# Two-layer model: latent attention, gated convolution, window pooling and gated feed-forward blocks

A Trainium2 kernel in Tile, and a series of changes to it. Each change is traced through the code, then its result is given.

The list `stream` names every weight tile in order of use: `fetch` loads one by DMA into a `raw` slot, `prepare` splits it into `hi` and `lo` parts, and `weights` hands out the next while preparing ahead. Each product with a `stream` weight is three matmuls (`mm3`) into PSUM banks, six of them rotating under tag `ps`, with `aux` and `conv` as two single banks. Layer one runs a gated convolution, whose taps are queued in `work` and `pe_work`, beside eight attention heads. Layer two replaces that mixer by banded pooling, and each layer ends in a gated feed-forward block. The SBUF pools `p_m`, `p_xg`, `p_a` and `p_g` open and close by phase, and the framework derives all waits and slot reuse from the tiles that instructions read and write.

## The inputs

The reference program's inputs, by name, type and shape:

~~~text
x: float32 [1, 512, 1024]
positions: int32 [1, 512]
norm_mix_e: float32 [1, 1024]
w_in: float32 [1, 1024, 1696]
conv_w: float32 [1, 31, 512]
conv_b: float32 [1, 512]
conv_ln_g: float32 [1, 512]
conv_ln_b: float32 [1, 512]
q_norm_g: float32 [1, 384]
w_uq: float32 [1, 384, 768]
kv_norm_g: float32 [1, 256]
w_ukv: float32 [1, 256, 1024]
w_out: float32 [1, 1024, 1024]
norm_mix_o: float32 [1, 1024]
pool_w: float32 [1, 4, 256, 256]
pool_scale: float32 [1, 1024]
norm_ffn: float32 [2, 1024]
w_up: float32 [2, 1024, 5632]
ffn_conv_w: float32 [2, 3, 2816]
ffn_conv_b: float32 [2, 2816]
w_down: float32 [2, 2816, 1024]
final_norm: float32 [1024]
~~~

## The kernel

This version passes the check below.

~~~python
import math
from contextlib import ExitStack
import concourse.bass as bass
import concourse.tile as tile
from concourse import mybir
from concourse._compat import with_exitstack
F32 = mybir.dt.float32
F32R = mybir.dt.float32r
I32 = mybir.dt.int32
AF = mybir.ActivationFunctionType
ALU = mybir.AluOpType
AX = mybir.AxisListType
P = 128
S = 512
DM = 1024
KD = DM // P
DFF = 2816
NF = DFF // P
HEADS = 8
CW = 31
EPS = 1e-6
SCALE = 1.0 / math.sqrt(96.0)
NEG = -3.0e36
WINDOWS = (2, 4, 8, 16)
BIG = 1.5 * 2.0**23
HUGE = 1.5 * 2.0**34
TURN_LIMIT = 0.4999999
RSQRT_MAGIC = float(0x5F3759DF)
C_NE, C_CB, C_LG, C_LB, C_QG, C_KG, C_NO, C_PS, C_NF, C_FN = 0, 8, 12, 16, 20, 23, 25, 33, 41, 57
C_CW = 65
C_FW = C_CW + CW * 4
C_FB = C_FW + 2 * 3 * NF
N_COL = C_FB + 2 * NF
WARM = 40
PE_TAPS = 16
W_PAD, T_PAD, R_PAD = 48, 80, 184
GLU, LAT, BLK, END = 3, 4, 2, 0
@with_exitstack
def kernel_body(
    ctx: ExitStack,
    tc: tile.TileContext,
    xT: bass.AP,
    pos: bass.AP,
    cols: bass.AP,
    w_in0: bass.AP,
    w_in1: bass.AP,
    w_uq: bass.AP,
    w_ukv: bass.AP,
    w_out: bass.AP,
    pool_w: bass.AP,
    w_up: bass.AP,
    w_down: bass.AP,
    turns: bass.AP,
    squares: bass.AP,
    mask: bass.AP,
    bands: bass.AP,
    out: bass.AP,
):
    nc = tc.nc
    act, dve, pool, pe = nc.scalar, nc.vector, nc.gpsimd, nc.tensor
    p_c = ctx.enter_context(tc.tile_pool(name="consts", bufs=1))
    p_x = ctx.enter_context(tc.tile_pool(name="resid", bufs=KD))
    p_w = ctx.enter_context(tc.tile_pool(name="weights", bufs=3))
    p_t = ctx.enter_context(tc.tile_pool(name="temps", bufs=8))
    p_s = ctx.enter_context(tc.tile_pool(name="small", bufs=16))
    p_d = ctx.enter_context(tc.tile_pool(name="bounce", bufs=1, space=bass.MemoryType.DRAM))
    p_ps = ctx.enter_context(tc.tile_pool(name="psum", bufs=6, space=bass.MemoryType.PSUM))
    count = [0]
    def uid(s):
        count[0] += 1
        return f"{s}{count[0]}"
    def bank():
        return p_ps.tile([P, S], F32, tag="ps", name=uid("ps"))
    def aux(tag="aux"):
        return p_ps.tile([P, S], F32, tag=tag, bufs=1, name=uid(tag))
    def temp():
        return p_t.tile([P, 2 + S], F32, tag="t", name=uid("t"))[:, :S]
    def small(n=4, dt=F32):
        return p_s.tile([P, 8], dt, tag=f"s{dt}", name=uid("s"))[:, :n]
    def split(dst, src):
        i = act.copy(dst[0], src)
        dve.tensor_tensor(dst[1], src, dst[0].bitcast(F32), op=ALU.subtract)
        return i
    def split_scaled(dst, src, scale):
        act.activation(dst[0], src, AF.Copy, scale=scale)
        dve.scalar_tensor_tensor(
            dst[1], src, scale, dst[0].bitcast(F32), op0=ALU.mult, op1=ALU.subtract
        )
    def mm3(ps, a, b, start, stop):
        pe.matmul(ps, a[0], b[0], start=start, stop=False)
        pe.matmul(ps, a[0], b[1], start=False, stop=False)
        pe.matmul(ps, a[1], b[0], start=False, stop=stop)
    def pair(t, lo=0, hi=S):
        if isinstance(t, tuple):
            return t[0][:, lo:hi], t[1][:, lo:hi]
        return t[:, 0, lo:hi], t[:, 1, lo:hi]
    def halves(pl, tag, n, bufs):
        hl = [[pl.tile([P, S], F32R, tag=tag + i, bufs=bufs, name=uid(tag + i)) for _ in range(n)]
              for i in "hl"]
        return list(zip(*hl))
    def part(w, i, n=P):
        return w[0][:, i * n : (i + 1) * n], w[1][:, i * n : (i + 1) * n]
    def rows_of(t, a, b):
        return t[a:b, 0, :], t[a:b, 1, :]
    stream = (
        [(w_in0[k], 512) for k in range(KD)]
        + [(w_in1[m], 1024) for m in (4, 5, 6, 7, 8, 9, 0, 1, 2, 3)]
        + [(w_uq[0], 768), (w_ukv[0], 1024), (w_ukv[1], 1024)]
        + [(w_uq[i], 768) for i in (1, 2, 3)]
        + [(w_out[i], 1024) for i in (0, 1, 2, 4, 5, 6, 3, 7)]
    )
    for l in range(2):
        if l:
            stream += [(pool_w[i], 1024) for i in range(2)]
        stream += [(w_up[2 * NF * l + i], 1024) for i in range(2 * NF)]
        stream += [(w_down[NF * l + i], 1024) for i in range(NF)]
    raws, ready = [], []
    p_w.tile([P, W_PAD], F32, tag="pad", bufs=1, name="w_pad")
    given = [0]
    def fetch():
        src, n = stream[len(raws)]
        raw = p_w.tile([P, 1024], F32, tag="raw", name=uid("raw"))[:, :n]
        nc.sync.dma_start(raw, src)
        raws.append(raw)
    def prepare():
        i = len(ready)
        if i == len(raws):
            fetch()
        n = stream[i][1]
        hi = p_w.tile([P, 1024], F32R, tag="hi", name=uid("hi"))[:, :n]
        lo = p_w.tile([P, 1024], F32R, tag="lo", name=uid("lo"))[:, :n]
        copied = split((hi, lo), raws[i])
        raws[i] = None
        ready.append((hi, lo))
        return copied
    def weights(ahead=1):
        given[0] += 1
        while len(ready) < min(given[0] + ahead, len(stream)):
            prepare()
        w = ready[given[0] - 1]
        ready[given[0] - 1] = None
        return w
    idle = p_c.tile([P, P], mybir.dt.bfloat16, name="idle")
    dve.memset(idle, 0.0)
    p_t.tile([P, T_PAD], F32, tag="pad", bufs=1, name="t_pad")
    misc = p_s.tile([P, 24], F32, tag="misc", bufs=1, name="misc")
    spare, floor, q_scale = misc[:, 0:1], misc[:, 4:8], misc[:, 8:12]
    mv = misc[:, 12:20].rearrange("p (a b) -> p a b", b=2)
    dve.memset(spare, 1.0)
    act.activation(spare, spare, AF.Copy)
    ps = bank()
    for _ in range(WARM):
        pe.matmul(ps[:, :P], idle, idle, start=True, stop=True)
    col = p_c.tile([P, N_COL], F32, name="col")
    nc.sync.dma_start(col[:, :C_CW], cols[:, :C_CW])
    def c(i):
        return col[:, i : i + 1]
    sq = p_c.tile([P, 3, P], F32, name="sq")
    ident, ones, fold_kr = sq[:, 0, :], sq[:, 1, :], sq[:, 2, :]
    causal = p_c.tile([P, S], F32, name="causal")
    held = []
    def behind(i):
        held[:] = [i]
    def rsqrt(v, n=4):
        t, y, w = small(n, I32), small(n), small(n)
        dve.tensor_scalar(t, v.bitcast(I32), 1, None, op0=ALU.logical_shift_right)
        dve.tensor_scalar(
            y.bitcast(I32), t, -1.0, RSQRT_MAGIC, op0=ALU.mult, op1=ALU.add
        )
        for _ in range(3):
            dve.tensor_tensor(w, y, y, op=ALU.mult)
            dve.scalar_tensor_tensor(w, w, -0.5, v, op0=ALU.mult, op1=ALU.mult)
            last = dve.scalar_tensor_tensor(y, w, 1.5, y, op0=ALU.add, op1=ALU.mult)
        behind(last)
        return y
    class Squares:
        def __init__(self, n, engine=None):
            self.n, self.parts, self.engine = n, [], engine or pool
        def add(self, src, last=False):
            t = p_t.tile([P, S], F32, tag="sqr", bufs=3, name=uid("sqr"))
            act.activation(t, src, AF.Square)
            if self.parts and not last:
                self.engine.tensor_tensor(self.parts[0], self.parts[0], t, op=ALU.add)
            else:
                self.parts.append(t)
    def rstd(stats, blocks=range(4), floor=None, keep=None):
        ps = aux()
        nb = len(blocks)
        v = small(nb * len(stats))
        for k, st in enumerate(stats):
            for i, b in enumerate(blocks):
                at = 2 * (nb * k + i)
                for n, t in enumerate(st.parts):
                    pe.matmul(
                        ps[:, at : at + 2], t[:, b * P : (b + 1) * P], ones[:, 0:2],
                        start=n == 0, stop=n == len(st.parts) - 1,
                    )
            cols_of = ps[:, 2 * nb * k : 2 * nb * (k + 1) : 2]
            vk = v[:, nb * k : nb * (k + 1)]
            if floor is None:
                dve.tensor_scalar(vk, cols_of, 1.0 / st.n, EPS, op0=ALU.mult, op1=ALU.add)
            else:
                dve.scalar_tensor_tensor(
                    vk, cols_of, 1.0 / st.n, floor, op0=ALU.mult, op1=ALU.add
                )
        if keep is not None:
            dve.tensor_scalar(keep, v, EPS, None, op0=ALU.mult)
        return rsqrt(v, nb * len(stats))
    def spread_bank(r, blocks=2, tag="aux"):
        ps = aux(tag)
        for i in range(blocks):
            d = p_t.tile([P, P], F32, tag="diag", bufs=3, name=uid("d"))
            dve.tensor_scalar(d, ident, r[:, i : i + 1], None, op0=ALU.mult)
            pe.matmul(ps[:, i * P : (i + 1) * P], ones, d, start=True, stop=True)
        return ps[:, : blocks * P]
    def spread(r, dst):
        act.copy(dst, spread_bank(r, 4))
    def rows_tile():
        return p_t.tile([P, S], F32, tag="rows", bufs=2, name=uid("rows"))
    p_pad = tc.alloc_tile_pool(name="pad", bufs=1, side="right")
    p_pad.tile([P, R_PAD], F32, name="pad")
    p_m = tc.alloc_tile_pool(name="mixer", bufs=1, side="left", reuse_waits="tile")
    p_xg = tc.alloc_tile_pool(name="xg0", bufs=KD, side="right", reuse_waits="tile")
    def xg_tiles(pl):
        return halves(pl, "xg", KD, KD)
    x = []
    xg = xg_tiles(p_xg)
    stat = Squares(DM)
    for k in range(KD):
        xk = p_x.tile([P, S], F32, tag="x", name=uid("x"))
        nc.sync.dma_start(xk, xT[k * P : (k + 1) * P, :])
        x.append(xk)
        fetch()
        if k < 3:
            opened = prepare()
        split_scaled(pair(xg[k]), xk, c(C_NE + k))
    nc.sync.dma_start(sq, squares)
    nc.sync.dma_start(col[:, C_CW:], cols[:, C_CW:])
    pos_i = p_t.tile([P, 64], I32, tag="rope_i", bufs=1, name="pos_i")
    nc.sync.dma_start(pos_i, pos)
    dig = p_t.tile([P, 6], F32, tag="rope_d", bufs=1, name="dig")
    nc.sync.dma_start(dig, turns)
    nc.sync.dma_start(causal, mask)
    ah = p_t.tile([P, 64], F32R, tag="rope_h", bufs=1, name="ah")
    rt = temp().rearrange("p (j t) -> p j t", t=64)
    pr, rd = (
        p_m.tile([P, 2, S], F32, tag="k", bufs=2, name=uid("rope"))
        .rearrange("p a b -> p (a b)")[:, :640].rearrange("p (j t) -> p j t", t=64)
        for _ in range(2)
    )
    ang, al, yt, yc, rr = (rt[:, i, :] for i in range(5))
    trig = rt[:, 5:8, :]
    ctab = [p_m.tile([P, S], F32, name=f"ctab{e}") for e in range(2)]
    ktab = p_m.tile([P, S], F32, tag="q", bufs=3, name="ktab")
    def fold(v, r, m):
        dve.tensor_scalar(r, v, m, -m, op0=ALU.add, op1=ALU.add)
        dve.tensor_tensor(v, v, r, op=ALU.subtract)
    def rotary():
        dve.tensor_copy(yt, pos_i)
        dve.tensor_scalar(ang, yt, dig[:, 0:1], None, op0=ALU.mult)
        dve.tensor_copy(ah, ang)
        dve.tensor_tensor(al, ang, ah.bitcast(F32), op=ALU.subtract)
        for j in range(5):
            d = dig[:, 1 + j : 2 + j]
            dve.tensor_scalar(pr[:, 2 * j, :], ah.bitcast(F32), d, None, op0=ALU.mult)
            dve.tensor_scalar(pr[:, 2 * j + 1, :], al, d, None, op0=ALU.mult)
        fold(pr, rd, HUGE)
        fold(pr, rd, BIG)
        dve.tensor_reduce(yt, pr.rearrange("p j t -> p t j"), axis=AX.X, op=ALU.add)
        fold(yt, rr, BIG)
        dve.tensor_scalar(yc, yt, 0.25, None, op0=ALU.add)
        fold(yc, rr, BIG)
        for v in (yt, yc):
            dve.tensor_scalar(v, v, -TURN_LIMIT, TURN_LIMIT, op0=ALU.max, op1=ALU.min)
        for i, (v, s) in enumerate(((yc, 1.0), (yt, -1.0), (yt, 1.0))):
            act.activation(trig[:, i, :], v, AF.Sin, scale=s * 2.0 * math.pi)
        bounce = p_d.tile([64, S], F32, name="rope_rows")
        for g, i in enumerate((0, 0, 1, 2)):
            nc.sync.dma_start(
                bounce[g * 16 : (g + 1) * 16, :].rearrange("f (b t) -> (f b) t", b=8),
                trig[:, i, :],
            )
        pool.memset(ctab[0][0:64, :], 1.0)
        pool.memset(ctab[1][64:128, :], 1.0)
        nc.sync.dma_start(ctab[0][64:128, :], bounce)
        nc.sync.dma_start(ctab[1][0:64, :], bounce)
        nc.sync.dma_start(ktab[0:64, :], bounce)
        nc.sync.dma_start(ktab[64:128, :], bounce)
    with tc.issue_after(opened.ins):
        for k in range(KD):
            stat.add(x[k])
    acc4 = [bank() for _ in range(4)]
    for k in range(KD):
        w = weights(2)
        for m in range(4):
            mm3(acc4[m], part(w, m), pair(xg[k]), k == 0, k == KD - 1)
        if k == 5:
            r0 = rstd([stat], keep=floor)
    rows0 = rows_tile()
    spread(r0, rows0)
    rotary()
    def project():
        w = weights()
        ps = bank()
        for k in range(KD):
            mm3(ps, part(w, k), pair(xg[k]), k == 0, k == KD - 1)
        return ps
    u, ys, work, pe_work = [], [], [], []
    def conv(m):
        cw = C_CW + CW * m
        side = p_m.tile([P, S], F32, tag="side", bufs=4, name=uid("side"))
        ys.append(side)
        st = {}
        def open_acc():
            st["acc"] = aux("conv")
            act.activation(
                st["acc"], u[m][:, CW - 1 : CW - 1 + S], AF.Identity,
                bias=c(C_CB + m), scale=c(cw + CW - 1),
            )
        def pe_tap(j):
            if j == 0:
                st["acc"] = aux()
            d = p_m.tile([P, P], F32, tag="tapped", bufs=4, name=uid("tap"))
            pool.tensor_scalar(d, ident, c(cw + j), None, op0=ALU.mult)
            pe.matmul(st["acc"], d, u[m][:, j : j + S], start=j == 0, stop=j == PE_TAPS - 1)
        def tap(j):
            while m == 3 and pe_work:
                pe_work.pop(0)()
            if not st:
                open_acc()
            i = dve.scalar_tensor_tensor(
                st["acc"], u[m][:, j : j + S], c(cw + j), st["acc"],
                op0=ALU.mult, op1=ALU.add,
            )
            if held:
                tc.add_manual_dep(
                    i.ins, held.pop().ins.name,
                    mybir.DependencyInfo(
                        mybir.DependencyClass.NoSync, mybir.DependencyReason.DATA
                    ),
                    reason="background",
                )
        def close():
            bias = c(C_CB + m) if m == 3 else 0.0
            act.activation(side, st["acc"], AF.Identity, bias=bias, scale=1.0)
        n_pe = PE_TAPS if m == 3 else 0
        pe_work.extend((lambda j=j: pe_tap(j)) for j in range(n_pe))
        work.extend((lambda j=j: tap(j)) for j in range(n_pe, CW if m == 3 else CW - 1))
        work.append(close)
    def pump(nd, np_=0):
        for _ in range(min(np_, len(pe_work))):
            pe_work.pop(0)()
        for _ in range(min(nd, len(work))):
            work.pop(0)()
    def glu(ps_a, ps_g):
        t = temp()
        dve.tensor_tensor(t, ps_g, rows0, op=ALU.mult)
        s = temp()
        act.activation(s, t, AF.Sigmoid)
        if len(u) == 3:
            act.activation(spare, s[:, 0:1], AF.Exp)
        dve.tensor_tensor(s, s, rows0, op=ALU.mult)
        ut = p_m.tile([P, 640], F32, tag="u", bufs=4, name=uid("u"))[:, : CW - 1 + S]
        pool.memset(ut[:, : CW - 1], 0.0)
        dve.tensor_tensor(ut[:, CW - 1 :], ps_a, s, op=ALU.mult)
        u.append(ut)
        conv(len(u) - 1)
    def s4():
        return p_m.tile([P, 2, S], F32R, tag="s4", bufs=8, name=uid("s4"))
    glu(acc4[0], acc4[1])
    glu(acc4[2], acc4[3])
    def latent(n, gain, width):
        parts, stat = [], Squares(width, dve)
        for m in range(n):
            ps = project()
            parts.append(s4())
            split_scaled(pair(parts[m]), ps, c(gain + m))
            stat.add(ps)
            pump(LAT)
        return parts, stat
    cq, stat_q = latent(3, C_QG, 384)
    ckv, stat_kv = latent(2, C_KG, 256)
    ps = project()
    dve.tensor_tensor(ktab, ktab, rows0, op=ALU.mult)
    kt = temp()
    dve.tensor_tensor(kt, ps, ktab, op=ALU.mult)
    r = rstd([stat_q, stat_kv], floor=floor)
    r_q, r_kv = r[:, 0:4], r[:, 4:8]
    dve.tensor_scalar(q_scale, r_q, SCALE, None, op0=ALU.mult)
    for _ in range(2):
        ps_a = project()
        pump(GLU)
        ps_g = project()
        glu(ps_a, ps_g)
        pump(GLU)
    p_xg.release()
    p_a = tc.alloc_tile_pool(name="attn", bufs=1, side="right", reuse_waits="tile")
    keys = [p_m.tile([P, 2, S], F32, tag="k", bufs=2, name=f"keys{i}") for i in range(2)]
    def keys_of(hp):
        ps = bank()
        for k in range(2):
            mm3(ps, part(wk, k * 4 + hp), pair(ckv[k]), k == 0, k == 1)
        if hp == 0:
            spread(r_kv, rows_kv)
        ks = keys[hp % 2]
        for e in range(2):
            a, b = e * 64, e * 64 + 64
            dve.tensor_tensor(ks[a:b, e, :], ps[a:b, :], rows_kv[a:b, :], op=ALU.mult)
    qs, probs, pts, sums, att = {}, {}, {}, {}, []
    wq = [None]
    def queries(h):
        e = h % 2
        if e == 0:
            wq[0] = weights()
        ps = bank()
        for k in range(3):
            mm3(ps, part(wq[0], e * 3 + k), pair(cq[k]), k == 0, k == 2)
        q = p_m.tile([P, S], F32, tag="q", bufs=3, name=uid("q"))
        dve.tensor_tensor(q, ps, ctab[e], op=ALU.mult)
        qs[h] = q
    def scores(h):
        q, key = qs.pop(h), keys[h // 2 % 2][:, h % 2, :]
        pb = p_a.tile([P, 1280], F32, tag="prob", bufs=3, name=uid("prob"))
        mx, nb, ls = small(), small(), small()
        blocks, at = [], 0
        for i in range(4):
            w = (i + 1) * P
            ps = bank()
            pe.matmul(ps[:, :w], q[:, i * P : (i + 1) * P], key[:, :w], start=True, stop=True)
            p = pb[:, at : at + w]
            at += w
            dve.tensor_tensor_reduce(
                out=p, in0=ps[:, :w], in1=causal[:, S - w :], scale=1.0,
                scalar=-3.0e38, op0=ALU.add, op1=ALU.max, accum_out=mx[:, i : i + 1],
            )
            blocks.append(p)
            if i % 2:
                two = slice(i - 1, i + 1)
                dve.scalar_tensor_tensor(
                    nb[:, two], mx[:, two], -1.0, q_scale[:, two], op0=ALU.mult, op1=ALU.mult
                )
                for n in (i - 1, i):
                    act.activation(
                        blocks[n], blocks[n], AF.Exp, bias=nb[:, n : n + 1],
                        scale=q_scale[:, n : n + 1], accum_out=ls[:, n : n + 1],
                    )
            pump(BLK, i % 2)
        dve.reciprocal(ls, ls)
        for i in range(4):
            act.activation(blocks[i], blocks[i], AF.Copy, scale=ls[:, i : i + 1])
        probs[h] = blocks
        sums[h] = ls[:, 3:4]
    def transposes(h):
        blocks = probs.pop(h)
        pt = p_a.tile([P, 1280], F32, tag="pt", bufs=2, name=uid("pt"))
        at, views = 0, []
        for js in ((0,), (1, 3), (2,)):
            ps = bank()
            n = 0
            for j in js:
                views.append((j, pt[:, at + n : at + n + S - j * P]))
                for i in range(j, 4):
                    pe.transpose(ps[:, n : n + P], blocks[i][:, j * P : (j + 1) * P], ident)
                    n += P
            act.copy(pt[:, at : at + n], ps[:, :n])
            at += n
        pts[h] = [v for _, v in sorted(views, key=lambda v: v[0])]
    def values(h):
        hp, e = h // 2, h % 2
        if e == 0:
            att.append(s4())
        ps = bank()
        for j, pt in enumerate(pts.pop(h)):
            pe.matmul(
                ps[:, j * P :], vals[j][:, hp * P : (hp + 1) * P], pt,
                start=j == 0, stop=j == 3,
            )
        a = e * 64
        split(rows_of(att[hp], a, a + 64), ps[a : a + 64, :])
    rows_kv = rows_tile()
    queries(0)
    queries(1)
    ps = bank()
    pe.matmul(ps, fold_kr, kt, start=True, stop=True)
    for ks in keys:
        act.copy(ks[64:128, 0, :], ps[64:128, :])
        act.copy(ks[0:64, 1, :], ps[0:64, :])
    wk = weights()
    keys_of(0)
    wv = weights()
    vals = []
    for j in range(4):
        ps = bank()
        for k in range(2):
            mm3(ps, pair(ckv[k], j * P, (j + 1) * P), part(wv, k, S), k == 0, k == 1)
        v = p_a.tile([P, S], F32, tag="v", bufs=4, name=uid("v"))
        act.activation(v, ps, AF.Copy, scale=r_kv[:, j : j + 1])
        vals.append(v)
    for h in range(HEADS):
        scores(h)
        if h % 2 == 0 and h + 2 < HEADS:
            keys_of(h // 2 + 1)
        if h >= 1:
            transposes(h - 1)
        if h + 2 < HEADS:
            queries(h + 2)
        if h >= 2:
            values(h - 2)
        pump(END)
    pump(200, 200)
    accs = []
    def half(mp, ts, ks, first, w):
        if first and ks[0] == 0:
            accs.extend((bank(), bank()))
        for k in ks:
            for m in range(2):
                mm3(
                    accs[2 * mp + m], part(w, k * 2 + m), pair(ts[k]),
                    first and k == 0, not first and k == 3,
                )
    last_sum = sums[HEADS - 1]
    values(HEADS - 2)
    w0 = weights()
    half(0, att, (0, 1, 2), True, w0)
    transposes(HEADS - 1)
    act.activation(spare, last_sum, AF.Silu)
    w1 = weights()
    half(1, att, (0, 1, 2), True, w1)
    yts = []
    for i in range(4):
        ps = aux(("aux", "conv")[i % 2])
        for m in range(4):
            pe.transpose(ps[:, m * P : (m + 1) * P], ys[m][:, i * P : (i + 1) * P], ident)
        st = p_s.tile([P, 6], F32, tag="bn", bufs=2, name=uid("bn"))
        dve.bn_stats(out=st, in_=ps)
        dve.bn_aggr(out=mv[:, i, :], in_=st)
        yn = temp()
        act.copy(yn, ps)
        yts.append(yn)
    values(HEADS - 1)
    half(0, att, (3,), True, w0)
    half(1, att, (3,), True, w1)
    v = small()
    dve.tensor_scalar(v, mv[:, :, 1], EPS, None, op0=ALU.add)
    r_ln = rsqrt(v)
    for i in range(4):
        dve.tensor_scalar(
            yts[i], yts[i], mv[:, i, 0:1], r_ln[:, i : i + 1],
            op0=ALU.subtract, op1=ALU.mult,
        )
    us = []
    w2 = weights()
    for m in range(4):
        if m % 2 == 0:
            half(2, att, (m, m + 1), True, w2)
        ps = aux(("aux", "conv")[m % 2])
        for i in range(4):
            pe.transpose(ps[:, i * P : (i + 1) * P], yts[i][:, m * P : (m + 1) * P], ident)
        t = temp()
        act.activation(t, ps, AF.Silu, bias=c(C_LB + m), scale=c(C_LG + m))
        um = s4()
        split(pair(um), t)
        us.append(um)
    p_a.release()
    p_xg = tc.alloc_tile_pool(name="xg1", bufs=KD, side="right", reuse_waits="tile")
    xg = xg_tiles(p_xg)
    stat = Squares(DM)
    def residual(ps, m, gain, scale=None, apart=False):
        if scale is None:
            dve.tensor_tensor(x[m], ps, x[m], op=ALU.add)
        else:
            dve.scalar_tensor_tensor(x[m], ps, scale, x[m], op0=ALU.mult, op1=ALU.add)
        apart = apart and m == KD - 1
        if apart:
            stat.add(x[m], last=True)
        if gain is not None:
            split_scaled(pair(xg[m]), x[m], c(gain + m))
        if not apart:
            stat.add(x[m])
    ws = [weights(0), weights(0), weights(0)]
    for k in range(4):
        for m in range(6):
            mm3(accs[m], part(ws[m // 2], k * 2 + m % 2), pair(us[k]), False, k == 3)
    for m in range(6):
        residual(accs[m], m, C_NF)
    half(3, att, range(4), True, weights())
    half(3, us, range(4), False, weights())
    for m in (6, 7):
        residual(accs[m], m, C_NF)
    p_m.release()
    p_g = tc.alloc_tile_pool(name="gate", bufs=NF, side="left", reuse_waits="tile")
    def gslots(n):
        return halves(p_g, "g", n, NF)
    def up(layer):
        rows = rows_tile()
        fw = C_FW + layer * 3 * NF
        gs, slots = [], gslots(NF)
        def gate(f, pu, pv):
            ut = p_t.tile([P, 2 + S], F32, tag="t", name=uid("t"))
            pool.memset(ut[:, 0:2], 0.0)
            dve.tensor_tensor(ut[:, 2 : 2 + S], pu, rows, op=ALU.mult)
            a = temp()
            act.activation(
                a, ut[:, 2 : 2 + S], AF.Identity,
                bias=c(C_FB + layer * NF + f), scale=c(fw + 2 * NF + f),
            )
            for j in range(2):
                dve.scalar_tensor_tensor(
                    a, ut[:, j : j + S], c(fw + j * NF + f), a, op0=ALU.mult, op1=ALU.add
                )
            act.activation(a, a, AF.Silu)
            b = temp()
            dve.tensor_tensor(b, pv, rows, op=ALU.mult)
            dve.tensor_tensor(b, a, b, op=ALU.mult)
            split(pair(slots[f]), b)
            gs.append(slots[f])
        wu, wv = weights(), weights()
        pu, pv = bank(), bank()
        for k in range(KD):
            mm3(pu, part(wu, k), pair(xg[k]), k == 0, k == KD - 1)
            mm3(pv, part(wv, k), pair(xg[k]), k == 0, k == KD - 1)
        held = [(pu, pv)]
        for f in range(1, NF):
            pu = project()
            if f == 2:
                spread(r, rows)
            pv = project()
            held.append((pu, pv))
            if f == 1:
                r = rstd([stat])
            else:
                while held:
                    gate(len(gs), *held.pop(0))
        return gs
    def down(gs, gain):
        nonlocal stat
        stat = Squares(DM)
        ws = {}
        for m in range(KD):
            if m == KD - 1 and gain is None:
                return last_down(gs, ws)
            ps = bank()
            for f in range(NF):
                n = m * NF + f
                if n % 8 == 0:
                    ws[n // 8] = weights()
                mm3(ps, part(ws[n // 8], n % 8), pair(gs[f]), f == 0, f == NF - 1)
            residual(ps, m, gain, apart=True)
            if gain is None:
                act.activation(x[m], x[m], AF.Copy, scale=c(C_FN + m))
    def last_down(gs, ws):
        m, H = KD - 1, S // 2
        done = p_t.tile([P, S], F32, tag="sqr", bufs=3, name=uid("sqr"))
        stat.parts.append(done)
        def finish(h, rows):
            a, b = h * H, (h + 1) * H
            copy = temp()[:, :H]
            act.copy(copy, rows)
            os = [t for pair_ in gslots(2) for t in pair_]
            for lo, eng, queue in (
                (0, dve, nc.sync), (6, pool, nc.scalar), (2, dve, nc.sync), (4, dve, nc.sync)
            ):
                o = os.pop(0).bitcast(F32).rearrange("p (m t) -> p m t", t=H)
                r = rows if eng is dve else copy
                for k in range(2):
                    eng.tensor_tensor(o[:, k, :], x[lo + k][:, a:b], r, op=ALU.mult)
                queue.dma_start(
                    out[lo * P : (lo + 2) * P, a:b].rearrange("(m p) t -> p m t", p=P), o
                )
        def last_rstd():
            v, y, w = small(2), small(2), small(2)
            for i in range(2):
                ps = (rest[i])[:, 0:2]
                pe.matmul(ps, done[:, (2 + i) * P : (3 + i) * P], ones[:, 0:2], start=False, stop=True)
                dve.tensor_scalar(
                    v[:, i : i + 1], ps[:, 0:1], 1.0 / DM, EPS, op0=ALU.mult, op1=ALU.add
                )
            act.activation(y, v, AF.Sqrt)
            dve.reciprocal(y, y)
            dve.tensor_tensor(w, y, y, op=ALU.mult)
            dve.scalar_tensor_tensor(w, w, -0.5, v, op0=ALU.mult, op1=ALU.mult)
            dve.scalar_tensor_tensor(y, w, 1.5, y, op0=ALU.add, op1=ALU.mult)
            return y
        for h in range(2):
            a, b = h * H, (h + 1) * H
            ps = bank()
            for f in range(NF):
                n = m * NF + f
                if n // 8 not in ws:
                    ws[n // 8] = weights()
                g = pair(gs[f], a, b)
                mm3(ps[:, :H], part(ws[n // 8], n % 8), g, f == 0, f == NF - 1)
                if h and f == 2:
                    r = rstd([stat], (0, 1))
                if h and f == 9:
                    finish(0, spread_bank(r))
                if h and f == 12:
                    rest = [aux(t) for t in ("aux", "conv")]
                    for i in range(2):
                        pe.matmul(
                            rest[i][:, 0:2], stat.parts[0][:, (2 + i) * P : (3 + i) * P],
                            ones[:, 0:2], start=True, stop=False,
                        )
            xm = x[m][:, a:b]
            dve.tensor_tensor(xm, ps[:, :H], xm, op=ALU.add)
            dve.tensor_tensor(done[:, a:b], xm, xm, op=ALU.mult)
            act.activation(xm, xm, AF.Copy, scale=c(C_FN + m))
            if h == 0:
                act.activation(spare, xm[:, 0:1], AF.Sqrt, scale=0.0)
        finish(1, spread_bank(last_rstd()))
    gs = up(0)
    down(gs, C_NO)
    firsts, mids = gslots(2), gslots(2)
    raw = p_w.tile([P, 1024], F32, tag="raw", name="band_raw")
    nc.sync.dma_start(raw, bands[:, 0:1024])
    for i in range(2):
        split(firsts[i], raw[:, i * S : (i + 1) * S])
    for i in range(2):
        raw = p_w.tile([P, 1024], F32, tag="raw", name=uid("band_raw"))[:, :768]
        nc.sync.dma_start(raw, bands[:, 1024 + 768 * i : 1792 + 768 * i])
        for n in range(2):
            act.copy(mids[i][n][:, :384], raw[:, n * 384 : (n + 1) * 384])
    zs, zps, zslots = [], [], gslots(8)
    for h in range(2):
        w = weights()
        for i in range(4):
            ps = aux("conv") if (h, i) == (0, 3) else bank()
            for g in range(2):
                for k in range(2):
                    mm3(
                        ps[:, g * 256 : (g + 1) * 256],
                        pair(xg[4 * h + 2 * g + k], i * P, (i + 1) * P),
                        part(w, 2 * g + k, 256), k == 0, k == 1,
                    )
            zps.append((i, ps))
            if (h, i) == (0, 2):
                r = rstd([stat])
            if (h, i) >= (0, 2):
                while zps:
                    i, ps = zps.pop(0)
                    z = zslots[len(zs)]
                    split_scaled(pair(z), ps, r[:, i : i + 1])
                    zs.append(z)
    stat = Squares(DM)
    p_xg.release()
    p_xg = tc.alloc_tile_pool(name="xg2", bufs=KD, side="right", reuse_waits="tile")
    xg = xg_tiles(p_xg)
    for m in range(KD):
        g, h = m // 2, m // 4
        ps = bank()
        for i in (0, 2, 1, 3):
            z = pair(zs[4 * h + i], (m % 4) * P, (m % 4 + 1) * P)
            q0 = min(i * P, 256)
            o = ps[:, q0 : q0 + 256]
            if i == 0:
                b, b_lo = part(firsts[g // 2], g % 2, 256)
            else:
                b0 = 0 if i == 3 else P
                b = mids[g // 2][g % 2][:, b0 : b0 + 256]
            pe.matmul(o, z[0], b, start=i == 0, stop=False)
            pe.matmul(o, z[1], b, start=False, stop=i == 3)
            if i == 0:
                pe.matmul(o, z[0], b_lo, start=False, stop=False)
        residual(ps, m, C_NF + KD, c(C_PS + m))
    gs = up(1)
    down(gs, None)
    p_xg.release()
    p_pad.release()
    p_g.release()
def layout(inputs):
    import numpy as np
    a = {k: np.asarray(v) for k, v in inputs.items()}
    f32 = np.float32
    def tiles(w, n=1024):
        return np.ascontiguousarray(w.reshape(-1, P, n))
    def by_col(w):
        K, M = w.shape
        return w.reshape(K // P, P, M // P, P).transpose(2, 1, 0, 3)
    o = {}
    o["xT"] = np.ascontiguousarray(a["x"][0].T)
    o["pos"] = np.ascontiguousarray(np.tile(a["positions"].reshape(8, 64), (16, 1)))
    cols = [
        v.reshape(-1, P)
        for v in (
            a["norm_mix_e"], a["conv_b"], a["conv_ln_g"], a["conv_ln_b"], a["q_norm_g"],
            a["kv_norm_g"], a["norm_mix_o"], a["pool_scale"], a["norm_ffn"], a["final_norm"],
            a["conv_w"][0].T.reshape(4, P, CW).transpose(0, 2, 1), a["ffn_conv_w"],
            a["ffn_conv_b"],
        )
    ]
    o["cols"] = np.ascontiguousarray(np.concatenate(cols, 0).T)
    w = a["w_in"][0]
    ag = [w[:, i * P : (i + 1) * P] for i in range(8)]
    o["w_in0"] = tiles(np.concatenate([ag[0], ag[4], ag[1], ag[5]], 1), 512)
    kr = w[:, 1664:1696]
    kr = np.concatenate([kr, kr[:, 16:], kr[:, :16]], 1)
    cq, ckv = w[:, 1024:1408], w[:, 1408:1664]
    rest = np.concatenate([ag[2], ag[6], ag[3], ag[7], cq, ckv, kr, kr], 1)
    o["w_in1"] = tiles(by_col(rest))
    w = a["w_uq"][0].reshape(384, HEADS, 96)
    nope, rope = w[:, :, :64], w[:, :, 64:]
    rope = np.concatenate([rope, rope[:, :, 16:], rope[:, :, :16]], 2)
    w = np.concatenate([nope, rope], 2)
    w[:, 1::2] = np.concatenate([rope, nope], 2)[:, 1::2]
    w = w.reshape(3, P, 4, 2, P).transpose(2, 1, 3, 0, 4)
    o["w_uq"] = tiles(w, 768)
    w = a["w_ukv"][0].reshape(2, P, HEADS, 2, 64).transpose(3, 1, 0, 2, 4)
    o["w_ukv"] = tiles(w)
    w = a["w_out"][0].reshape(2, 4, P, 4, 256).transpose(0, 3, 2, 1, 4)[::-1]
    o["w_out"] = tiles(w)
    w = a["pool_w"][0].reshape(2, 2, 2, P, 256).transpose(0, 3, 1, 2, 4)
    o["pool_w"] = tiles(w)
    ups, downs = [], []
    for l in range(2):
        t = by_col(a["w_up"][l]).reshape(2, NF, P, 1024)
        ups.append(t.transpose(1, 0, 2, 3).reshape(2 * NF, P, 1024))
        t = a["w_down"][l].reshape(NF, P, KD, P).transpose(2, 0, 1, 3)
        t = t.reshape(NF, 8, P, P).transpose(0, 2, 1, 3)
        downs.append(t.reshape(NF, P, 1024))
    o["w_up"] = np.ascontiguousarray(np.concatenate(ups, 0))
    o["w_down"] = np.ascontiguousarray(np.concatenate(downs, 0))
    turns = np.zeros((P, 6), f32)
    freq = 1.0 / (f32(10000.0) ** (np.arange(0, 32, 2, dtype=f32) / f32(32)))
    turns[:, 0] = np.repeat(freq.astype(f32), 8)
    turns[:, 1:] = [float.fromhex(h) for h in (
        "0x1.45ep-3", "0x1.306p-15", "0x1.b9p-28", "0x1.c88p-39", "0x1.529fc2p-54")]
    o["turns"] = turns
    sq = np.zeros((P, 3, P), f32)
    sq[:, 0] = np.eye(P)
    sq[:, 1] = 1.0
    i = np.arange(P)
    sq[:, 2] = (i[:, None] < 64) & (i[:, None] % 32 == i[None, :] % 32)
    o["squares"] = sq
    m = np.zeros((P, S), f32)
    m[:, S - P :] = np.where(i[:, None] >= i[None, :], 0.0, NEG)
    o["mask"] = m
    b = np.zeros((P, 2560), f32)
    for g, w in enumerate(WINDOWS):
        t = np.arange(256)
        inside = (t[None, :] >= i[:, None]) & (t[None, :] < i[:, None] + w)
        eye = t[None, :] == i[:, None]
        b[:, g * 256 : (g + 1) * 256] = inside / np.minimum(t + 1, w)[None, :] - eye
        s = 1024 + g * 384 + P
        b[:, s : s + 256] = inside / w - eye
    o["bands"] = b
    return o
_OUTS = [((DM, S), "float32")]
def kernel(**inputs):
    import numpy as np
    import concourse.bacc as bacc
    from concourse.bass_utils import run_bass_kernel_spmd
    nc = bacc.Bacc("TRN2", target_bir_lowering=False, num_devices=1)
    arrays, args = {}, []
    for name, a in layout(inputs).items():
        arrays[f"in_{name}_dram"] = a
        args.append(
            nc.dram_tensor(
                f"in_{name}_dram", a.shape, mybir.dt.from_np(a.dtype), kind="ExternalInput"
            ).ap()
        )
    for i, (shape, dtype) in enumerate(_OUTS):
        dt = mybir.dt.from_np(np.dtype(dtype))
        args.append(nc.dram_tensor(f"out_{i}_dram", shape, dt, kind="ExternalOutput").ap())
    with tile.TileContext(nc) as tc:
        kernel_body(tc, *args)
    r = run_bass_kernel_spmd(nc, [arrays], core_ids=[0])
    return np.ascontiguousarray(r.results[0]["out_0_dram"].T)[None]
~~~

## The check

Each version is built for the chip and then run in the instruction-level simulator with its race detector on. The run must end, and the outputs must be finite and agree with the reference within bounds. A version can fail by a data race (a PSUM bank conflict among them), a semaphore race, a deadlock, NaN or inf, wrong values, a read of memory that it has not written, or a refusal by the build. The simulator fills memory that was never written with NaN and refuses most reads of bytes that still belong to an earlier tile. Tile gives a tile its slot at its first write; tiles of one tag take their slots in the order in which the code first writes them, while other ready work may be reordered; a deadlock over slots is found when the kernel is built.

## Change 1, to the kernel above

~~~diff
--- before.py
+++ after.py
@@ -33,7 +33,7 @@
 N_COL = C_FB + 2 * NF
 WARM = 40
 PE_TAPS = 16
-W_PAD, T_PAD, R_PAD = 48, 80, 184
+PAD = 184
 GLU, LAT, BLK, END = 3, 4, 2, 0
 @with_exitstack
 def kernel_body(
@@ -115,7 +115,7 @@
         stream += [(w_up[2 * NF * l + i], 1024) for i in range(2 * NF)]
         stream += [(w_down[NF * l + i], 1024) for i in range(NF)]
     raws, ready = [], []
-    p_w.tile([P, W_PAD], F32, tag="pad", bufs=1, name="w_pad")
+    p_w.tile([P, P], F32, tag="pad", bufs=1, name="w_pad")
     given = [0]
     def fetch():
         src, n = stream[len(raws)]
@@ -142,7 +142,6 @@
         return w
     idle = p_c.tile([P, P], mybir.dt.bfloat16, name="idle")
     dve.memset(idle, 0.0)
-    p_t.tile([P, T_PAD], F32, tag="pad", bufs=1, name="t_pad")
     misc = p_s.tile([P, 24], F32, tag="misc", bufs=1, name="misc")
     spare, floor, q_scale = misc[:, 0:1], misc[:, 4:8], misc[:, 8:12]
     mv = misc[:, 12:20].rearrange("p (a b) -> p a b", b=2)
@@ -218,7 +217,7 @@
     def rows_tile():
         return p_t.tile([P, S], F32, tag="rows", bufs=2, name=uid("rows"))
     p_pad = tc.alloc_tile_pool(name="pad", bufs=1, side="right")
-    p_pad.tile([P, R_PAD], F32, name="pad")
+    p_pad.tile([P, PAD], F32, name="pad")
     p_m = tc.alloc_tile_pool(name="mixer", bufs=1, side="left", reuse_waits="tile")
     p_xg = tc.alloc_tile_pool(name="xg0", bufs=KD, side="right", reuse_waits="tile")
     def xg_tiles(pl):
@@ -360,7 +359,7 @@
         if len(u) == 3:
             act.activation(spare, s[:, 0:1], AF.Exp)
         dve.tensor_tensor(s, s, rows0, op=ALU.mult)
-        ut = p_m.tile([P, 640], F32, tag="u", bufs=4, name=uid("u"))[:, : CW - 1 + S]
+        ut = p_m.tile([P, CW - 1 + S], F32, tag="u", bufs=4, name=uid("u"))
         pool.memset(ut[:, : CW - 1], 0.0)
         dve.tensor_tensor(ut[:, CW - 1 :], ps_a, s, op=ALU.mult)
         u.append(ut)
~~~

The change narrows each `u` tile from 640 columns to `CW - 1 + S`, widens `w_pad` to `P` columns, drops `t_pad`, and renames the right-side pad constant to `PAD`. Two things are to be checked: whether every column of `u` that `open_acc`, `tap` and `pe_tap` read lies inside the tile and is written by `glu`, and whether all pools open together fit SBUF with the new pads.

`glu` fills each `u` tile with two writes. `pool.memset(ut[:, : CW - 1], 0.0)` covers columns 0 to 29, and `dve.tensor_tensor(ut[:, CW - 1 :], ps_a, s, op=ALU.mult)` covers 30 to 541, because `CW - 1 + S` is 542. `open_acc` reads 30 to 541. `tap` and `pe_tap` read `u[m][:, j : j + S]` with j at most 30, so the last window ends at column 541. `conv` is called after both writes, so every column read lies inside the tile and is written.

`w_pad` grows from 48 to 128 columns, 192 to 512 bytes per partition, which adds 320. The dropped `t_pad` held 80 columns, which is 320 bytes. `p_w` and `p_t` both stay open to the end, and `PAD` is still 184 columns, so their sum is unchanged. The four `u` slots shrink from 2,560 to 2,176 bytes while `p_m` is open. Once `p_m` is released, the pools beside `p_g` total the same bytes as in the kernel above, and its 44 slots of 2,048 bytes keep their room.

Verdict: it passes the check.

Result: the version passed the check.

## Change 2, to the kernel above

~~~diff
--- before.py
+++ after.py
@@ -33,7 +33,8 @@
 N_COL = C_FB + 2 * NF
 WARM = 40
 PE_TAPS = 16
-W_PAD, T_PAD, R_PAD = 48, 80, 184
+OFFSETS = (16, 48, 32)
+W_PAD, T_PAD, R_PAD = 80, 16, 120
 GLU, LAT, BLK, END = 3, 4, 2, 0
 @with_exitstack
 def kernel_body(
@@ -127,8 +128,12 @@
         if i == len(raws):
             fetch()
         n = stream[i][1]
-        hi = p_w.tile([P, 1024], F32R, tag="hi", name=uid("hi"))[:, :n]
-        lo = p_w.tile([P, 1024], F32R, tag="lo", name=uid("lo"))[:, :n]
+        hi, lo = (
+            p_w.tile([P, 1024], F32R, tag=f"{t}{i % 3}", bufs=1, name=uid(t))[:, :n]
+            for t in ("hi", "lo")
+        )
+        if i < 3:
+            p_w.tile([P, OFFSETS[i]], F32, tag=f"pad{i}", bufs=1, name=f"w_pad{i}")
         copied = split((hi, lo), raws[i])
         raws[i] = None
         ready.append((hi, lo))
@@ -298,7 +303,6 @@
             r0 = rstd([stat], keep=floor)
     rows0 = rows_tile()
     spread(r0, rows0)
-    rotary()
     def project():
         w = weights()
         ps = bank()
@@ -379,6 +383,7 @@
             pump(LAT)
         return parts, stat
     cq, stat_q = latent(3, C_QG, 384)
+    rotary()
     ckv, stat_kv = latent(2, C_KG, 256)
     ps = project()
     dve.tensor_tensor(ktab, ktab, rows0, op=ALU.mult)
~~~

The change gives `hi` and `lo` single-buffer tags chosen by `i % 3`, adds pads between them, resizes the other pads, and calls `rotary` after `latent(3, C_QG, 384)`. Two things are to be checked: whether each `hi`/`lo` slot's earlier tile, `wk` included, can finish its last read without waiting on the tile that reuses it, and whether `rotary` writes `ktab` and `ctab` before their first reads.

`prepare` gives weight i the tags `hi` and `lo` numbered `i % 3`, each with `bufs=1`, so weight i cannot be written before weight i − 3 has had its last read. Counting through `stream`, `wk` is weight 19 and the later `w_uq` tiles are 21 to 23. `keys_of` reads `wk` for four head pairs, and its last call, `keys_of(3)`, stands at h = 4. `weights` prepares one ahead, so `queries(2)`, at h = 0, prepares weight 22. Since 19 and 22 both leave remainder 1, it wants the single `hi1` slot that `wk` holds.

Weight 22 feeds `queries(4)`, called at h = 2, and that matmul is the first write of its `ps = bank()`. `keys_of(3)` takes a later bank of tag `ps`, and first writes of a tag follow code order. Weight 22 therefore waits for `keys_of(3)`, which waits for `queries(4)`, which waits for weight 22.

`rotary` still stands before the `ktab` product and before `queries` reads `ctab`, so that place holds. The slot circle stops the build.

Verdict: it deadlocks.

Result: the version deadlocked.

~~~text
DeadlockException: Deadlock detected!
Tile hi195_1064 (needed by I-1066, InstTensorCopy from kernel.py::82) is waiting for a slot of tag 'hi1' of pool 'weights' (bufs=1); all of that tag's slots are held by hi155_906.
Tile raw358_1793 (needed by I-1794, InstDMACopy from kernel.py::124) is waiting for a slot of tag 'raw' of pool 'weights' (bufs=3); all of that tag's slots are held by raw194_1062, raw327_1644, raw336_1688.
Tile hi337_1690 (needed by I-1692, InstTensorCopy from kernel.py::82) is waiting for a slot of tag 'hi2' of pool 'weights' (bufs=1); all of that tag's slots are held by hi231_1219.
If the tiles on a line above must be live at the same time, raise bufs= for their tag or give some of them another tag.
  line 869, in kernel: with tile.TileContext(nc) as tc:
~~~

## Change 3, to the kernel above

~~~diff
--- before.py
+++ after.py
@@ -33,7 +33,8 @@
 N_COL = C_FB + 2 * NF
 WARM = 40
 PE_TAPS = 16
-W_PAD, T_PAD, R_PAD = 48, 80, 184
+OFFSETS = (16, 48, 32)
+W_PAD, T_PAD, R_PAD = 80, 16, 120
 GLU, LAT, BLK, END = 3, 4, 2, 0
 @with_exitstack
 def kernel_body(
@@ -116,6 +117,10 @@
         stream += [(w_down[NF * l + i], 1024) for i in range(NF)]
     raws, ready = [], []
     p_w.tile([P, W_PAD], F32, tag="pad", bufs=1, name="w_pad")
+    for i, n in enumerate(OFFSETS):
+        for t in ("hi", "lo"):
+            p_w.tile([P, 1024], F32R, tag=f"{t}{i}", bufs=1, name=f"first_{t}{i}")
+        p_w.tile([P, n], F32, tag=f"pad{i}", bufs=1, name=f"w_pad{i}")
     given = [0]
     def fetch():
         src, n = stream[len(raws)]
@@ -127,8 +132,10 @@
         if i == len(raws):
             fetch()
         n = stream[i][1]
-        hi = p_w.tile([P, 1024], F32R, tag="hi", name=uid("hi"))[:, :n]
-        lo = p_w.tile([P, 1024], F32R, tag="lo", name=uid("lo"))[:, :n]
+        hi, lo = (
+            p_w.tile([P, 1024], F32R, tag=f"{t}{i % 3}", bufs=1, name=uid(t))[:, :n]
+            for t in ("hi", "lo")
+        )
         copied = split((hi, lo), raws[i])
         raws[i] = None
         ready.append((hi, lo))
@@ -298,7 +305,6 @@
             r0 = rstd([stat], keep=floor)
     rows0 = rows_tile()
     spread(r0, rows0)
-    rotary()
     def project():
         w = weights()
         ps = bank()
@@ -379,6 +385,7 @@
             pump(LAT)
         return parts, stat
     cq, stat_q = latent(3, C_QG, 384)
+    rotary()
     ckv, stat_kv = latent(2, C_KG, 256)
     ps = project()
     dve.tensor_tensor(ktab, ktab, rows0, op=ALU.mult)
~~~

The change declares six `first_` weight tiles and pads up front, has `prepare` use single-buffer tags chosen by `i % 3`, resizes pads, and moves `rotary` after the `cq` latents. Two things are to be checked: whether `rotary`'s scratch tiles get slots and `ktab` is complete before its product with `rows0`, and whether `wk`'s last read in `keys_of` can precede the write that reuses its slot.

`rotary` writes `rt` as one of eight `t` slots. The four temps of the two earlier `glu` calls are last read inside those calls. `pr` and `rd` fill both `k` slots, and `keys` is written only by later code. Two DMAs from `bounce` fill rows 0 to 63 and 64 to 127 of `ktab`, and the product with `rows0` comes after `latent(2, C_KG, 256)`. That place holds.

The `first_` tiles are never written, so they take no slot. `prepare` writes weight i into the single `hi` and `lo` slots numbered `i % 3`, where weight i − 3 must be finished. `wk` is weight 19. `queries(2)`, at h = 0, prepares one ahead and so prepares weight 22, in the same `hi1`. The last read of `wk` is `keys_of(3)` at h = 4. Its bank follows in tag `ps` the bank of `queries(4)` at h = 2, whose first write is a matmul on weight 22. Banks of a tag are first written in code order. So 22 waits for `keys_of(3)`, that for `queries(4)`, and that for 22: a deadlock.

Verdict: it deadlocks.

Result: the version deadlocked.

~~~text
DeadlockException: Deadlock detected!
Tile hi195_1070 (needed by I-1072, InstTensorCopy from kernel.py::82) is waiting for a slot of tag 'hi1' of pool 'weights' (bufs=1); all of that tag's slots are held by hi155_912.
Tile raw358_1799 (needed by I-1800, InstDMACopy from kernel.py::128) is waiting for a slot of tag 'raw' of pool 'weights' (bufs=3); all of that tag's slots are held by raw194_1068, raw327_1650, raw336_1694.
Tile hi337_1696 (needed by I-1698, InstTensorCopy from kernel.py::82) is waiting for a slot of tag 'hi2' of pool 'weights' (bufs=1); all of that tag's slots are held by hi231_1225.
If the tiles on a line above must be live at the same time, raise bufs= for their tag or give some of them another tag.
  line 871, in kernel: with tile.TileContext(nc) as tc:
~~~

## Change 4, to the kernel above

~~~diff
--- before.py
+++ after.py
@@ -33,7 +33,8 @@
 N_COL = C_FB + 2 * NF
 WARM = 40
 PE_TAPS = 16
-W_PAD, T_PAD, R_PAD = 48, 80, 184
+OFFSETS = (16, 48, 32)
+W_PAD, T_PAD, R_PAD = 80, 16, 120
 GLU, LAT, BLK, END = 3, 4, 2, 0
 @with_exitstack
 def kernel_body(
@@ -127,8 +128,8 @@
         if i == len(raws):
             fetch()
         n = stream[i][1]
-        hi = p_w.tile([P, 1024], F32R, tag="hi", name=uid("hi"))[:, :n]
-        lo = p_w.tile([P, 1024], F32R, tag="lo", name=uid("lo"))[:, :n]
+        hi = p_w.tile([P, 1040], F32R, tag="hi", name=uid("hi"))[:, :n]
+        lo = p_w.tile([P, 1040], F32R, tag="lo", name=uid("lo"))[:, :n]
         copied = split((hi, lo), raws[i])
         raws[i] = None
         ready.append((hi, lo))
@@ -298,7 +299,6 @@
             r0 = rstd([stat], keep=floor)
     rows0 = rows_tile()
     spread(r0, rows0)
-    rotary()
     def project():
         w = weights()
         ps = bank()
@@ -379,6 +379,7 @@
             pump(LAT)
         return parts, stat
     cq, stat_q = latent(3, C_QG, 384)
+    rotary()
     ckv, stat_kv = latent(2, C_KG, 256)
     ps = project()
     dve.tensor_tensor(ktab, ktab, rows0, op=ALU.mult)
~~~

The change allocates `hi` and `lo` at 1040 columns, resizes the three pads, defines `OFFSETS`, and calls `rotary` after `latent(3, C_QG, 384)` instead of after `spread(r0, rows0)`. Two things are to be checked: whether `rotary`'s tiles `rt`, `pr`, `rd` and `ktab` get slots and `ktab` is filled before its product with `rows0`, and whether the pools open alongside `p_g` still fit SBUF.

`rt` takes one of eight `t` slots at its first write, `dve.tensor_copy(yt, pos_i)` in `rotary`. The four temps of the two earlier `glu` calls are last read inside those calls. `pr` and `rd` take the two `k` slots, and `keys` needs them only in later code, after `rotary` has read them. `ktab` takes one of three `q` slots before any query tile. Two DMAs from `bounce` fill its 128 rows, and `dve.tensor_tensor(ktab, ktab, rows0, op=ALU.mult)` comes after `latent(2, C_KG, 256)`. Each `ctab` gets a memset half and a DMA half before `queries(0)`. Slots and values are therefore in place.

Sixteen more columns on `hi` and `lo` cost 64 bytes in each of six slots, 384 in all. `W_PAD` from 48 to 80 adds 128 bytes, `T_PAD` from 80 to 16 removes 256, and `R_PAD` from 184 to 120 removes 256. The sum is zero, and every size is a multiple of 32 bytes, so rounding adds nothing. `OFFSETS` allocates nothing. The pools beside `p_g` occupy the same total as in the kernel above, so its 88 KiB still fits.

Verdict: it passes the check.

Result: the version passed the check.

## Change 5, on top of change 4

~~~diff
--- before.py
+++ after.py
@@ -117,6 +117,10 @@
         stream += [(w_down[NF * l + i], 1024) for i in range(NF)]
     raws, ready = [], []
     p_w.tile([P, W_PAD], F32, tag="pad", bufs=1, name="w_pad")
+    for i, n in enumerate(OFFSETS):
+        for t in ("hi", "lo"):
+            p_w.tile([P, 1024], F32R, tag=f"{t}{i}", bufs=1, name=f"first_{t}{i}")
+        p_w.tile([P, n], F32, tag=f"pad{i}", bufs=1, name=f"w_pad{i}")
     given = [0]
     def fetch():
         src, n = stream[len(raws)]
~~~

The change declares, in `p_w`, six 1024-column tiles under tags `hi0` to `lo2` and three pads sized by `OFFSETS`, while `prepare` keeps using tags `hi` and `lo`. Two things are to be checked: whether no instruction reads a `first_` tile that nothing writes, and whether `p_w` with these tags fits SBUF together with the other pools open while `p_g` and `p_xg` are held.

The new loop discards what each `p_w.tile` call returns, so no instruction can name a `first_` tile. `prepare` still asks for tags `hi` and `lo`, which keep the pool's three buffers each. Nothing reads an unwritten tile.

A declared tag reserves its slots in the pool whether or not it is written. `p_w` already held 12,288 bytes of `raw`, 24,960 of `hi` and `lo`, and 320 of pad per partition. Six tiles of 4,096 bytes and pads of 64, 192 and 128 add 24,960, giving 62,528. The other SBUF pools opened before `p_xg` are `p_c` 5,312, `p_x` 16,384, `p_t` 29,024, `p_s` 1,184, `p_pad` 480 and `p_m` 71,680. The sum is 186,592 bytes.

The Trainium skill's page "SBUF — State Buffer" puts usable space near 208 KiB, or 212,992 bytes, which leaves about 26,400. The pool `xg0` needs 16 tiles of 2,048 bytes, or 32,768, and is more than 6,000 short. It opens long before `p_g`, which would also be short, so the build stops at `xg0`.

Verdict: the build refuses it.

Result: the version was refused by the build.

~~~text
ValueError: Not enough space for pool "xg0" with 32 kb per partition, max_allocated=0 in MemoryType.SB. There was 25.625 kb per partition left
  Pool allocated at kernel.py:228
  line 870, in kernel: kernel_body(tc, *args)
~~~
